# Finer-grained slot release in the GpSimd expert-row gather loop

A Trainium2 kernel in raw Bass, reviewed for correctness before it was run.

## The reference

~~~python
import math
import jax
import jax.numpy as jnp
from jax import lax
import numpy as np
D_MODEL = 1024
BATCH = 1
SEQ = 256
DEPTH = 1
DEC_BATCH = 8
DEC_SEQ = 16
PAST_LEN = 128
CHUNK = 64
D_MIX = D_MODEL
D_MLSTM = D_MIX // 2
H_M = 4
DH_M = D_MLSTM // H_M
D_ATT = D_MIX - D_MLSTM
H_A = 8
DH_A = D_ATT // H_A
H_IDX = 8
D_IDX = 64
TOPK_MAX = 256
N_BUCKETS = 32
MAX_DIST = 128
N_KEYS = 128
N_EXPERTS = N_KEYS * N_KEYS
PEER_HEADS = 8
D_PKEY = 256
PEER_TOPK = 16
PEER_BLOCK = 128
EPS = 1e-6
IN_SIZES = (D_MLSTM, D_MLSTM, D_MLSTM, D_MLSTM, H_M, H_M,
            D_ATT, D_ATT, D_ATT, H_IDX * D_IDX, D_IDX, H_IDX)
D_IN = sum(IN_SIZES)
kernel_name = 'hybrid_mlstm_dsa_peer_stream_step'
def _split_points():
    pts, acc = [], 0
    for s in IN_SIZES[:-1]:
        acc += s
        pts.append(acc)
    return pts
def rmsnorm(x, g):
    xf = x.astype(jnp.float32)
    y = xf * lax.rsqrt(jnp.mean(xf * xf, axis=-1, keepdims=True) + EPS)
    return (y * g.astype(jnp.float32)).astype(x.dtype)
def t5_bucket(rel):
    nb = N_BUCKETS // 2
    max_exact = nb // 2
    ret = jnp.where(rel > 0, nb, 0).astype(jnp.int32)
    n = jnp.abs(rel)
    nf = jnp.maximum(n, 1).astype(jnp.float32)
    large = max_exact + (jnp.log(nf / max_exact) / math.log(MAX_DIST / max_exact)
                         * (nb - max_exact)).astype(jnp.int32)
    large = jnp.minimum(large, nb - 1)
    return ret + jnp.where(n < max_exact, n, large)
def mlstm_chunk(state, q, k, v, ig, lf):
    C, n, m = state
    L = q.shape[1]
    bt = jnp.moveaxis(jnp.cumsum(lf, axis=1), 1, 2)
    igt = jnp.moveaxis(ig, 1, 2)
    causal = jnp.tril(jnp.ones((L, L), dtype=bool))
    dmat = jnp.where(causal, bt[..., :, None] - bt[..., None, :] + igt[..., None, :], -jnp.inf)
    inter = bt + m[..., None]
    m_t = jnp.maximum(inter, jnp.max(dmat, axis=-1))
    w_intra = jnp.exp(dmat - m_t[..., None])
    w_inter = jnp.exp(inter - m_t)
    s = jnp.einsum('blhd,bshd->bhls', q, k) * w_intra
    num = (jnp.einsum('bhls,bshd->blhd', s, v)
           + jnp.einsum('bhvk,blhk->blhv', C, q) * jnp.moveaxis(w_inter, 1, 2)[..., None])
    nq = jnp.sum(s, axis=-1) + w_inter * jnp.einsum('bhk,blhk->bhl', n, q)
    denom = jnp.maximum(jnp.abs(nq), jnp.exp(-m_t))
    h = num / jnp.moveaxis(denom, 1, 2)[..., None]
    m_new = m_t[..., -1]
    wk = jnp.exp(bt[..., -1:] - bt + igt - m_new[..., None])
    decay = jnp.exp(bt[..., -1] + m - m_new)
    C_new = decay[..., None, None] * C + jnp.einsum('bhs,bshv,bshk->bhvk', wk, v, k)
    n_new = decay[..., None] * n + jnp.einsum('bhs,bshk->bhk', wk, k)
    return h, (C_new, n_new, m_new)
def mlstm_mix(q, k, v, o, ipre, fpre, state, b_i, b_f, g_hn, blocked):
    B, L, _ = q.shape
    f32 = jnp.float32
    q = q.astype(f32).reshape(B, L, H_M, DH_M)
    k = k.astype(f32).reshape(B, L, H_M, DH_M) * (DH_M ** -0.5)
    v = v.astype(f32).reshape(B, L, H_M, DH_M)
    ig = ipre.astype(f32) + b_i.astype(f32)
    lf = jax.nn.log_sigmoid(fpre.astype(f32) + b_f.astype(f32))
    if blocked:
        nc = L // CHUNK
        def to_chunks(a):
            return jnp.moveaxis(a.reshape(B, nc, CHUNK, *a.shape[2:]), 1, 0)
        def step(carry, xs):
            h_c, carry = mlstm_chunk(carry, *xs)
            return carry, h_c
        state, h = lax.scan(step, state, (to_chunks(q), to_chunks(k), to_chunks(v),
                                          to_chunks(ig), to_chunks(lf)))
        h = jnp.moveaxis(h, 0, 1).reshape(B, L, H_M, DH_M)
    else:
        h, state = mlstm_chunk(state, q, k, v, ig, lf)
    h = h * lax.rsqrt(jnp.mean(h * h, axis=-1, keepdims=True) + EPS) * g_hn.astype(f32).reshape(H_M, DH_M)
    h = h.reshape(B, L, D_MLSTM) * jax.nn.sigmoid(o.astype(f32))
    return h, state
def dsa_attend(q, qi, w, q_pos, k_all, v_all, ki_all, rel_bias, topk):
    f32 = jnp.float32
    L = k_all.shape[1]
    limit = jnp.minimum((q_pos // CHUNK + 1) * CHUNK, L)
    adm = jnp.arange(L, dtype=jnp.int32)[None, :] < limit[:, None]
    rel = jax.nn.relu(jnp.einsum('bqhd,bld->bqhl', qi, ki_all).astype(f32) * (D_IDX ** -0.5))
    iscore = jnp.einsum('bqh,bqhl->bql', w.astype(f32), rel)
    iscore = jnp.where(adm[None], iscore, -jnp.inf)
    _, idx = lax.top_k(iscore, topk)
    valid = idx < limit[None, :, None]
    k_sel = jax.vmap(lambda kb, ib: kb[ib])(k_all, idx)
    v_sel = jax.vmap(lambda vb, ib: vb[ib])(v_all, idx)
    bias = jnp.moveaxis(rel_bias[t5_bucket(idx - q_pos[None, :, None])], -1, 1)
    logits = (jnp.einsum('bqhd,bqkhd->bhqk', q, k_sel).astype(f32) * (DH_A ** -0.5)
              + bias.astype(f32))
    p = jax.nn.softmax(jnp.where(valid[:, None], logits, -jnp.inf), axis=-1)
    return jnp.einsum('bhqk,bqkhd->bqhd', p.astype(v_sel.dtype), v_sel)
def dsa_prompt(q, qi, w, k, v, ki, rel_bias):
    B, S = q.shape[:2]
    nb = S // CHUNK
    topk = min(TOPK_MAX, S // 4)
    pos = jnp.arange(S, dtype=jnp.int32).reshape(nb, CHUNK)
    def blk(a):
        return jnp.moveaxis(a.reshape(B, nb, CHUNK, *a.shape[2:]), 1, 0)
    def one(xs):
        qb, qib, wb, pb = xs
        return dsa_attend(qb, qib, wb, pb, k, v, ki, rel_bias, topk)
    out = lax.map(one, (blk(q), blk(qi), blk(w), pos))
    return jnp.moveaxis(out, 0, 1).reshape(B, S, D_ATT)
def peer(x, w_pq, subkeys, pu, pv):
    f32 = jnp.float32
    T = x.shape[0]
    qp = (x @ w_pq).reshape(T, PEER_HEADS, 2, D_PKEY // 2)
    s = jnp.einsum('thcd,hcnd->thcn', qp, subkeys).astype(f32)
    s1, i1 = lax.top_k(s[:, :, 0], PEER_TOPK)
    s2, i2 = lax.top_k(s[:, :, 1], PEER_TOPK)
    cand = (s1[..., :, None] + s2[..., None, :]).reshape(T, PEER_HEADS, PEER_TOPK * PEER_TOPK)
    cidx = (i1[..., :, None] * N_KEYS + i2[..., None, :]).reshape(T, PEER_HEADS, PEER_TOPK * PEER_TOPK)
    top_s, sel = lax.top_k(cand, PEER_TOPK)
    eidx = jnp.take_along_axis(cidx, sel, axis=-1)
    g = jax.nn.softmax(top_s, axis=-1)
    u = pu[eidx]
    vv = pv[eidx]
    a = jax.nn.gelu(jnp.einsum('thkd,td->thk', u, x).astype(f32))
    return jnp.einsum('thk,thkd->td', (g * a).astype(vv.dtype), vv).astype(x.dtype)
def peer_tokens(x, w_pq, subkeys, pu, pv, blocked):
    if blocked:
        T = x.shape[0]
        out = lax.map(lambda xb: peer(xb, w_pq, subkeys, pu, pv),
                      x.reshape(T // PEER_BLOCK, PEER_BLOCK, x.shape[-1]))
        return out.reshape(T, x.shape[-1])
    return peer(x, w_pq, subkeys, pu, pv)
def layer_forward(x, mstate, past, norm_mix, w_in, b_i, b_f, g_hn, w_out,
                  norm_ffn, w_pq, subkeys, pu, pv, rel_bias):
    B, L, D = x.shape
    blocked = past is None
    xn = rmsnorm(x, norm_mix)
    (m_q, m_k, m_v, m_o, m_i, m_f, a_q, a_k, a_v, i_q, i_k, i_w) = jnp.split(
        jnp.einsum('bld,de->ble', xn, w_in), _split_points(), axis=-1)
    h_m, mstate = mlstm_mix(m_q, m_k, m_v, m_o, m_i, m_f, mstate, b_i, b_f, g_hn, blocked)
    q = a_q.reshape(B, L, H_A, DH_A)
    k = a_k.reshape(B, L, H_A, DH_A)
    v = a_v.reshape(B, L, H_A, DH_A)
    qi = i_q.reshape(B, L, H_IDX, D_IDX)
    w = i_w.astype(jnp.float32) * (H_IDX ** -0.5)
    if blocked:
        h_a = dsa_prompt(q, qi, w, k, v, i_k, rel_bias)
    else:
        pk, pvv, pki = past
        k_all = jnp.concatenate([pk, k.astype(pk.dtype)], axis=1)
        v_all = jnp.concatenate([pvv, v.astype(pvv.dtype)], axis=1)
        ki_all = jnp.concatenate([pki, i_k.astype(pki.dtype)], axis=1)
        q_pos = pk.shape[1] + jnp.arange(L, dtype=jnp.int32)
        topk = min(TOPK_MAX, k_all.shape[1] // 4)
        h_a = dsa_attend(q, qi, w, q_pos, k_all, v_all, ki_all, rel_bias, topk).reshape(B, L, D_ATT)
    mix = jnp.concatenate([h_m.astype(x.dtype), h_a.astype(x.dtype)], axis=-1)
    h = x + jnp.einsum('ble,ed->bld', mix, w_out)
    hn = rmsnorm(h, norm_ffn)
    y = h + peer_tokens(hn.reshape(B * L, D), w_pq, subkeys, pu, pv, blocked).reshape(B, L, D)
    return y, (k, v, i_k), mstate
def setup_inputs(seed: int = 0) -> dict:
    key = jax.random.key(seed)
    ks = jax.random.split(key, 24)
    f32 = jnp.float32
    def nrm(k, shape, s):
        return jax.random.normal(k, shape, f32) * s
    return {
        'x_prompt': nrm(ks[0], (BATCH, SEQ, D_MODEL), 1.0),
        'x_sample': nrm(ks[1], (DEC_BATCH, DEC_SEQ, D_MODEL), 1.0),
        'cache_k': nrm(ks[2], (DEPTH, DEC_BATCH, PAST_LEN, H_A, DH_A), 1.0),
        'cache_v': nrm(ks[3], (DEPTH, DEC_BATCH, PAST_LEN, H_A, DH_A), 1.0),
        'cache_kidx': nrm(ks[4], (DEPTH, DEC_BATCH, PAST_LEN, D_IDX), 1.0),
        'state_C': nrm(ks[5], (DEPTH, DEC_BATCH, H_M, DH_M, DH_M), 0.3),
        'state_n': nrm(ks[6], (DEPTH, DEC_BATCH, H_M, DH_M), 0.3),
        'state_m': nrm(ks[7], (DEPTH, DEC_BATCH, H_M), 0.5),
        'norm_mix': 1.0 + nrm(ks[8], (DEPTH, D_MODEL), 0.02),
        'w_in': nrm(ks[9], (DEPTH, D_MODEL, D_IN), D_MODEL ** -0.5),
        'b_igate': nrm(ks[10], (DEPTH, H_M), 0.1),
        'b_fgate': jnp.linspace(3.0, 6.0, H_M, dtype=f32)[None, :] + nrm(ks[11], (DEPTH, H_M), 0.1),
        'g_headnorm': 1.0 + nrm(ks[12], (DEPTH, D_MLSTM), 0.02),
        'w_out': nrm(ks[13], (DEPTH, D_MIX, D_MODEL), D_MIX ** -0.5),
        'norm_ffn': 1.0 + nrm(ks[14], (DEPTH, D_MODEL), 0.02),
        'w_peer_q': nrm(ks[15], (DEPTH, D_MODEL, PEER_HEADS * D_PKEY), D_MODEL ** -0.5),
        'peer_subkeys': nrm(ks[16], (DEPTH, PEER_HEADS, 2, N_KEYS, D_PKEY // 2), (D_PKEY // 2) ** -0.5),
        'peer_u': nrm(ks[17], (DEPTH, N_EXPERTS, D_MODEL), D_MODEL ** -0.5),
        'peer_v': nrm(ks[18], (DEPTH, N_EXPERTS, D_MODEL), 0.5),
        'rel_bias': nrm(ks[19], (N_BUCKETS, H_A), 0.5),
        'norm_final': 1.0 + nrm(ks[20], (D_MODEL,), 0.02),
    }
def reference(x_prompt, x_sample, cache_k, cache_v, cache_kidx, state_C, state_n, state_m,
              norm_mix, w_in, b_igate, b_fgate, g_headnorm, w_out, norm_ffn,
              w_peer_q, peer_subkeys, peer_u, peer_v, rel_bias, norm_final):
    f32 = jnp.float32
    y_p, y_s = x_prompt, x_sample
    pk, pv, pki, pC, pn, pm = [], [], [], [], [], []
    sk, sv, ski, sC, sn, sm = [], [], [], [], [], []
    for l in range(DEPTH):
        lw = (norm_mix[l], w_in[l], b_igate[l], b_fgate[l], g_headnorm[l], w_out[l],
              norm_ffn[l], w_peer_q[l], peer_subkeys[l], peer_u[l], peer_v[l], rel_bias)
        b = y_p.shape[0]
        zero = (jnp.zeros((b, H_M, DH_M, DH_M), f32), jnp.zeros((b, H_M, DH_M), f32),
                jnp.zeros((b, H_M), f32))
        y_p, (k_, v_, ki_), (c_, n_, m_) = layer_forward(y_p, zero, None, *lw)
        pk.append(k_)
        pv.append(v_)
        pki.append(ki_)
        pC.append(c_.astype(state_C.dtype))
        pn.append(n_.astype(state_n.dtype))
        pm.append(m_.astype(state_m.dtype))
        mst = (state_C[l].astype(f32), state_n[l].astype(f32), state_m[l].astype(f32))
        y_s, (k_, v_, ki_), (c_, n_, m_) = layer_forward(
            y_s, mst, (cache_k[l], cache_v[l], cache_kidx[l]), *lw)
        sk.append(k_)
        sv.append(v_)
        ski.append(ki_)
        sC.append(c_.astype(state_C.dtype))
        sn.append(n_.astype(state_n.dtype))
        sm.append(m_.astype(state_m.dtype))
    y_prompt = rmsnorm(y_p, norm_final)
    y_sample = rmsnorm(y_s, norm_final)
    new_k_prompt = jnp.stack(pk)
    new_v_prompt = jnp.stack(pv)
    new_kidx_prompt = jnp.stack(pki)
    new_C_prompt = jnp.stack(pC)
    new_n_prompt = jnp.stack(pn)
    new_m_prompt = jnp.stack(pm)
    new_k_sample = jnp.stack(sk)
    new_v_sample = jnp.stack(sv)
    new_kidx_sample = jnp.stack(ski)
    new_C_sample = jnp.stack(sC)
    new_n_sample = jnp.stack(sn)
    new_m_sample = jnp.stack(sm)
    return (y_prompt, y_sample, new_k_prompt, new_v_prompt, new_kidx_prompt,
            new_C_prompt, new_n_prompt, new_m_prompt,
            new_k_sample, new_v_sample, new_kidx_sample,
            new_C_sample, new_n_sample, new_m_sample)
_drawn_inputs = setup_inputs
def setup_inputs(seed=0):
    import zlib
    import numpy as np
    out = dict(_drawn_inputs(seed))
    spreads = {}
    factors = {}
    for name, (base, spread) in spreads.items():
        noise = np.random.default_rng([zlib.crc32(name.encode()), seed]).standard_normal(out[name].shape)
        drawn = base * np.exp(spread * noise) if base else spread * noise
        out[name] = jnp.asarray(drawn.astype(out[name].dtype))
    for name, factor in factors.items():
        out[name] = (out[name] * factor).astype(out[name].dtype)
    return out
~~~

## The kernel before

This version passed the check below.

Parts that the change does not touch are left out, as marked.

~~~python
from contextlib import ExitStack
import concourse.bass as bass
from concourse import mybir
F32 = mybir.dt.float32
U32 = mybir.dt.uint32
ALU = mybir.AluOpType
ACT = mybir.ActivationFunctionType
AX = mybir.AxisListType
P = 128
DM = 1024
KC = DM // P
NT = 3
T = NT * P
PROMPT = 256
HM, DH = 4, 128
HA, DA = 8, 64
JP = HA // 2
NB, LS = 8, 16
PAST = 128
LK = PAST + LS
DX = DH + 1
TOPK_P, TOPK_S = 64, 36
NSUB = 128
HC = 16
PK = 16
HK = 8 * PK
EPS = 1e-6
NEG = -1e30
TAKEN = -3e38
WS = 144
SLOTS = 8
HALF = SLOTS // 2
ROUNDS = HK // SLOTS
BANKS = 6
ORDER = (2, 0, 1)
# ... lines 36 to 87 left out
def encoder_kernel(nc, d):
# ... lines 89 to 91 left out
    CC, NCONST = const_columns()
    with ExitStack() as ctx:
        arena = ctx.enter_context(nc.sbuf_tensor("arena", [P, 52992], F32))
        ps = ctx.enter_context(nc.psum_tensor("ps", [P, 8, 512], F32))
        def sem(name):
            return ctx.enter_context(nc.semaphore(name))
# ... lines 98 to 113 left out
        XR, XN, MIX, RING, CONST = 0, 3072, 6144, 9216, 21504
# ... lines 115 to 120 left out
        R_R, R_LF, R_TMP, R_MT, R_MP, R_G, R_WIN, R_WK = row
        wslot = [at(RING + 4096 * i, KC, 512) for i in range(3)]
        w_small = at(RING, KC, WS)
        KT = at(RING, JP, NB, LK)
        V = at(RING + 4608, NB, 512)
# ... lines 126 to 159 left out
        AB = 29440
# ... lines 161 to 168 left out
        MB = AB + 7552
# ... lines 170 to 179 left out
        CT = at(MB + 11158, HM, NB, DX)
        CP = at(MB + 15286, HM, DX)
# ... lines 182 to 184 left out
        TB = at(MB + 2560, HA, 384)
# ... lines 186 to 194 left out
        L = at(MB + 11664, NB, LK)
# ... lines 196 to 200 left out
        PB = AB + 9216
# ... lines 202 to 211 left out
        sel = at(o + 896, 8, PK).bitcast(U32)
        sela = at(o + 1024, HK).bitcast(U32)
        selb = at(o + 1152, HK).bitcast(U32)
        selaf = at(o + 1280, 8, PK)
        selbf = at(o + 1408, 8, PK)
        e1 = at(o + 1536, 8, PK)
        e2 = at(o + 1664, 8, PK)
        gates = at(o + 1792, NT, 8, PK)
        eidx = at(o + 2176, NT, HK).bitcast(U32)
        aslot = at(o + 2560, SLOTS)
        gslot = at(o + 2568, SLOTS)
        wslot_e = at(o + 2576, SLOTS)
        isl = [at(o + 2584 + HALF * g, HALF).bitcast(U32) for g in range(2)]
        pad = at(o + 2592, 1)
        diag = at(o + 2600, SLOTS, P)
        o += 2600 + SLOTS * P
        slot_at = [RING + 2 * DM * i for i in range(6)] + [XN, o]
        slots = [at(a, 2 * DM) for a in slot_at]
        filled_s = sem("psum_filled")
        read_v = sem("psum_read_by_vector")
        read_a = sem("psum_read_by_scalar")
        x_in = sem("x_in")
        con_in = sem("constants_in")
        rows_in = sem("row_constants_in")
        bias_in = sem("relative_bias_in")
        w_in = [sem(f"weights_in_{i}") for i in range(3)]
        cache_in = sem("cache_in")
        state_in = sem("state_in")
        gffn_in = sem("ffn_gains_in")
        subk_in = sem("subkeys_in")
        bvec_out = sem("bias_vector_out")
        tb_in = sem("bias_table_in")
        out_s = sem("outputs_out")
        state_out = sem("state_out")
        v_chain = sem("vector_chain")
        a_chain = sem("scalar_chain")
        p_chain = sem("gpsimd_chain")
        ss1 = sem("square_sums")
        sq1 = sem("roots")
        xs_ok = sem("x_scaled")
        gate_a = sem("gate_scalar_steps")
        gate_v = sem("gate_vector_steps")
        mv_ones = sem("value_ones")
        zeros_p = sem("zeros_by_gpsimd")
        wexp_in = sem("exponents_masked")
        wexp_ok = sem("weights_exponentiated")
        pT_ok = sem("weighted_scores")
        qd_ok = sem("stream_queries")
        vw_ok = sem("weighted_values")
        wkm_ok = sem("stream_weights")
        ct_ok = sem("state_decayed")
        ml_done = sem("mlstm_heads_done")
        hnorm_ok = sem("heads_normed")
        cn_ok = sem("new_state_ready")
        av_mat = sem("indexer_spread_ready")
        rel_ok = sem("stream_relu_ready")
        negs_ok = sem("selection_ready")
        kbd_ok = sem("block_keys_ready")
        kt_ok = sem("stream_keys_ready")
        pn0_ok = sem("stream_probs_zeroed")
        sm_in = sem("softmax_shifted")
        sm_ex = sem("softmax_exponentiated")
        pS_ok = sem("stream_probs_ready")
        relu_used = sem("relu_used")
        pP_ok = sem("prompt_probs_ready")
        mix_ok = sem("mix_ready")
        h_ok = sem("h_ready")
        hn_ok = sem("hn_ready")
        idx_ok = sem("experts_ready")
        isl_ok = sem("index_slots_ready")
        landed = [sem(f"row_landed_{s}") for s in range(SLOTS)]
        used = sem("rows_used")
        a_ok = sem("dots_ready")
        ge_ok = sem("gelus_ready")
        w_ok = sem("expert_weights_ready")
        diag_ok = sem("diagonals_ready")
        acc_read = sem("tile_sum_read")
        y_ok = sem("y_ready")
        def n_read(name, eng):
            return sum(e == eng for _, e in plan[:index[name] + 1])
        def filled(eng, name):
            eng.wait_ge(filled_s, index[name] + 1)
        def was_read(eng, name):
            e = plan[index[name]][1]
            eng.wait_ge(read_v if e == "V" else read_a, n_read(name, e))
        def bank(name):
            return ps[:, index[name] % BANKS, :]
        last_job = {0: "iw", 1: "mq3", 2: "mk3", 3: "mv2", 4: "mo2", 5: "aq3", 6: "ak3", 7: "av2", 8: "iq3",
                    9: "y20", 10: "y21", 11: "qp3", 12: "qp7", 13: "qp11", 14: "qp15"}
        block = ctx.enter_context(nc.Block())
        @block.sync
        def _(sp):
            def load_w(c):
                if c >= 3:
                    filled(sp, last_job[c - 3])
                if c == 0:
                    sp.dma_start(w_small, d["w_small"]).then_inc(w_in[0], 16)
                elif c < 9:
                    sp.dma_start(wslot[c % 3], d["w_in"][c - 1]).then_inc(w_in[c % 3], 16)
                elif c < 11:
                    sp.dma_start(wslot[c % 3], d["w_out"][c - 9]).then_inc(w_in[c % 3], 16)
                else:
                    sp.dma_start(wslot[c % 3], d["w_pq"][c - 11]).then_inc(w_in[c % 3], 16)
            sp.dma_start(xr, d["x"].rearrange("(t p) n -> p t n", p=P)).then_inc(x_in, 16)
            load_w(0)
            load_w(1)
            filled(sp, "bvec")
            load_w(2)
            for c in range(3, 9):
                load_w(c)
            filled(sp, "iq3")
            for j in range(JP):
                sp.dma_start(KT[:, j, :, 0:PAST], d["cache_k"][:, j]).then_inc(cache_in, 16)
            sp.dma_start(V, d["cache_v"]).then_inc(cache_in, 16)
            sp.dma_start(kiT2[:, :, 0:PAST], d["cache_kidx"]).then_inc(cache_in, 16)
            was_read(sp, "ik2")
            sp.dma_start(d["new_kidx"], ikT2[0:DA, :]).then_inc(out_s, 16)
            was_read(sp, "ak3")
            sp.dma_start(d["new_k"], akT).then_inc(out_s, 16)
            was_read(sp, "av2")
            sp.dma_start(d["new_v"], av).then_inc(out_s, 16)
            sp.wait_ge(gate_v, 6)
            sp.dma_start(d["new_m"], mtl).then_inc(out_s, 16)
            sp.wait_ge(cn_ok, HM)
            sp.dma_start(d["new_C_s"], CT).then_inc(state_out, 16)
            sp.dma_start(d["new_C_p"], CP).then_inc(state_out, 16)
            was_read(sp, "bvec")
            sp.dma_start(d["scratch"][:, :, 0:511], over(bvec, 1, P)).then_inc(bvec_out, 16)
            sp.wait_ge(bvec_out, 16)
            sp.wait_ge(state_out, 32)
            sp.wait_ge(ml_done, 1)
            sp.dma_start(TB, bass.AP(d["scratch"].tensor, 127, [[511, P], [512 * P, HA], [1, 384]])).then_inc(tb_in, 16)
            for h in range(HA):
                sp.dma_start(arena[LS * h:LS * h + LS, MB + 5632:MB + 5632 + LK],
                             bass.AP(d["scratch"].tensor, 512 * P * h + 127, [[511, LS], [1, LK]])).then_inc(tb_in, 16)
            filled(sp, "oS1")
            for c in range(9, 14):
                load_w(c)
            filled(sp, "y21")
            sp.dma_start(subk, d["subkeys"]).then_inc(subk_in, 16)
            load_w(14)
            for n, t in enumerate(ORDER):
                sp.wait_ge(y_ok, n + 1)
                sp.dma_start(d["y"][P * t:P * t + P, :], xr[:, t, :]).then_inc(out_s, 16)
            sp.wait_ge(out_s, 16 * (4 + NT))
        @block.gpsimd
        def _(pool):
            chain = [0]
            def link(ins):
                chain[0] += 1
                ins.then_inc(p_chain, 1)
                pool.wait_ge(p_chain, chain[0])
            nc.gpsimd.memset(qbd, 0.0)
            nc.gpsimd.memset(qibd, 0.0).then_inc(zeros_p, 1)
            nc.gpsimd.memset(mv1[:, :, :, DH:DX], 1.0).then_inc(mv_ones, 1)
            was_read(pool, "xT21")
            filled(pool, "xT21")
            nc.gpsimd.memset(qdf, 0.0).then_inc(zeros_p, 1)
            pool.wait_ge(mv_ones, 1)
            was_read(pool, "mv2")
            pool.wait_ge(wkm_ok, 1)
            pool.wait_ge(state_in, 16)
            for h in range(HM):
                if h:
                    filled(pool, f"CN{h - 1}2")
                for t in range(2):
                    nc.gpsimd.tensor_tensor(vw[:, NB + t, :], mv1[:, t, h, :],
                                            cols[:, 2, t, h:h + 1].broadcast_to([P, DX]), ALU.mult)
                nc.gpsimd.tensor_tensor(vw[:, 0:NB, :], over(mv1[:, 2, h, :], 1, NB),
                                        over(wkm[:, h, :], 2, DX), ALU.mult).then_inc(vw_ok, 1)
                filled(pool, f"NUM{h}")
                was_read(pool, "decay")
                nc.gpsimd.tensor_tensor(CT[:, h], CT[:, h], over(decb[:, h, :], 2, DX), ALU.mult).then_inc(ct_ok, 1)
            pool.wait_ge(ml_done, 1)
            pool.wait_ge(state_out, 32)
            nc.gpsimd.memset(kbd, 0.0)
            nc.gpsimd.memset(pnf, 0.0).then_inc(pn0_ok, 1)
            link(nc.gpsimd.memset(ikbd, 0.0))
            was_read(pool, "ik2")
            was_read(pool, "ak3")
            pool.wait_ge(cache_in, 16 * (JP + 2))
            nc.gpsimd.tensor_copy(KT[:, :, :, PAST:LK],
                                  akT[:, :, PROMPT:T].rearrange("p j (b t) -> p j b t", b=NB))
            nc.gpsimd.tensor_copy(kiT2[:, :, PAST:LK],
                                  ikT2[:, PROMPT:T].rearrange("p (b t) -> p b t", b=NB)).then_inc(kt_ok, 1)
            pool.wait_ge(kt_ok, 1)
            for e in range(2):
                r = slice(64 * e, 64 * e + 64)
                link(nc.gpsimd.tensor_copy(ikbd[r, e, :], ikT2[r, 0:PROMPT]))
                nc.gpsimd.tensor_copy(kbd[r, :, e, :], akT[r, :, 0:PROMPT]).then_inc(kbd_ok, 1)
                pool.wait_ge(kbd_ok, e + 1)
            def gather(n, t, i, first):
                done = n * ROUNDS + i
                for g in range(2):
                    if not first:
                        pool.wait_ge(used, done * SLOTS - SLOTS + HALF * g + HALF)
                    nc.gpsimd.tensor_copy(isl[g], eidx[:, t, bass.ds(i * SLOTS + HALF * g, HALF)]).then_inc(isl_ok, 1)
                    pool.wait_ge(isl_ok, done * 2 + g + 1)
                    nc.gpsimd.tensor_tensor(pad, pad, pad, ALU.mult)
                    for s in range(HALF):
                        nc.gpsimd.indirect_dma_start(
                            slots[HALF * g + s], None, d["peer_uv"],
                            bass.IndirectOffsetOnAxis(ap=isl[g][:, s:s + 1], axis=0)).then_inc(landed[HALF * g + s], 16)
            for n, t in enumerate(ORDER):
                pool.wait_ge(idx_ok, n + 1)
                if n == 0:
                    link(nc.gpsimd.memset(pad, 0.0))
                    gather(n, t, 0, True)
                with pool.Fori(int(n == 0), ROUNDS) as i:
                    gather(n, t, i, False)
        @block.scalar
        def _(act):
            chain = [0]
            def link(ins):
                chain[0] += 1
                ins.then_inc(a_chain, 1)
                act.wait_ge(a_chain, chain[0])
            act.dma_start(at(CONST, NCONST), d["consts"]).then_inc(con_in, 16)
            act.dma_start(gmix, d["g_mix"]).then_inc(con_in, 16)
            act.dma_start(onehot, d["onehot"]).then_inc(bias_in, 16)
            act.dma_start(relb, d["rel_bias"]).then_inc(bias_in, 16)
            act.dma_start(at(hs_lo, 1282, parts=HM), d["rowconsts"]).then_inc(rows_in, 16)
            act.dma_start(R_MP, d["m_prev"]).then_inc(rows_in, 16)
            act.dma_start(CT, d["state_C"]).then_inc(state_in, 16)
            act.dma_start(ghn, d["g_hn"].partition_broadcast(P)).then_inc(con_in, 16)
            act.dma_start(gffn, d["g_ffn"].partition_broadcast(P)).then_inc(gffn_in, 16)
            act.dma_start(gfin, d["g_fin"].partition_broadcast(P)).then_inc(gffn_in, 16)
            act.wait_ge(ss1, 1)
            act.activation(st[:, 4:7], st[:, 0:3], ACT.Sqrt).then_inc(sq1, 1)
            def read(name, out, func=ACT.Copy, src=None, **kw):
                filled(act, name)
                act.activation(out, src, func, **kw).then_inc(read_a, 1)
            act.wait_ge(rows_in, 32)
            read("gate_i", R_R, ACT.Identity, bank("gate_i")[0:HM, 0:T], bias=bgate[:, 0:1])
            read("gate_f", R_LF, ACT.Identity, bank("gate_f")[0:HM, 0:T], bias=bgate[:, 1:2])
            was_read(act, "gate_f")
            link(act.activation(R_TMP, R_LF, ACT.Abs))
            link(act.activation(R_TMP, R_TMP, ACT.Exp, scale=-1.0))
            act.activation(R_TMP, R_TMP, ACT.Ln, bias=1.0).then_inc(gate_a, 1)
            read("ik2", ikT2, ACT.Copy, bank("ik2")[:, 0:T])
            for g in range(4):
                read(f"mq{g}", mqT[:, g, :], ACT.Copy, bank(f"mq{g}")[:, 0:T])
            for g in range(4):
                read(f"mk{g}", mkT[:, g, :], ACT.Copy, bank(f"mk{g}")[:, 0:T], scale=DH ** -0.5)
            act.wait_ge(gate_v, 5)
            link(act.activation(R_WIN, R_WIN, ACT.Exp))
            link(act.activation(R_TMP, R_MT, ACT.Exp, scale=-1.0))
            act.activation(R_WK, R_WK, ACT.Exp).then_inc(gate_a, 1)
            for t in range(NT):
                read(f"mo{t}", mo[:, t, :], ACT.Exp, bank(f"mo{t}"), scale=-1.0)
            for g in range(4):
                read(f"ak{g}", akT[:, g, :], ACT.Copy, bank(f"ak{g}")[:, 0:T])
            read("winter", winb, ACT.Copy, bank("winter"))
            was_read(act, "cols")
            for h in range(HM):
                act.wait_ge(wexp_in, h + 1)
                a = arg[:, h % 2, :]
                act.activation(a[:, 0:256], a[:, 0:256], ACT.Exp, bias=cols[:, 0, 0, h:h + 1])
                act.activation(a[:, 256:384], a[:, 256:384], ACT.Exp, bias=cols[:, 0, 1, h:h + 1])
                act.activation(a[:, 384:512], a[:, 384:512], ACT.Exp, bias=cols[:, 0, 2, h:h + 1]).then_inc(wexp_ok, 1)
            act.wait_ge(ss1, 2)
            act.activation(st[:, 12:24], st[:, 0:12], ACT.Sqrt).then_inc(sq1, 1)
            for t in range(NT):
                read(f"hmT{t}", mixT[:, 0:4, P * t:P * t + P], ACT.Copy,
                     bank(f"hmT{t}").rearrange("p (c t) -> p c t", c=4))
            act.wait_ge(sm_in, 1)
            act.activation(L, L, ACT.Exp).then_inc(sm_ex, 1)
            for i in range(2):
                read(f"pTp{i}", pTp[:, 4 * i:4 * i + 4, :], ACT.Copy,
                     bank(f"pTp{i}").rearrange("p (b t) -> p b t", b=4))
            for i in range(2):
                read(f"pTn{i}", pTn[:, 4 * i:4 * i + 4, :], ACT.Copy,
                     bank(f"pTn{i}").rearrange("p (b t) -> p b t", b=4))
            for q in range(2):
                nk = P * (q + 1)
                for j in range(JP):
                    n = q * JP + j
                    if n >= 2:
                        act.wait_ge(relu_used, n - 1)
                    read(f"rp{q}{j}", relbuf[:, n % 2, 0:2 * nk], ACT.Relu, bank(f"rp{q}{j}")[:, 0:2 * nk])
                act.wait_ge(sm_in, 2 + q)
                act.activation(at(Lpf, HA * nk), at(Lpf, HA * nk), ACT.Exp).then_inc(sm_ex, 1)
                for i in range(2 * (q + 1)):
                    k, hh = divmod(i, 2)
                    read(f"pp{q}{i}", pTb[:, k, 4 * hh:4 * hh + 4, :], ACT.Copy,
                         bank(f"pp{q}{i}").rearrange("p (h t) -> p h t", h=4))
            act.wait_ge(ss1, 3)
            act.activation(st[:, 4:7], st[:, 0:3], ACT.Sqrt).then_inc(sq1, 1)
            for t in range(NT):
                for i in range(2):
                    read(f"hnT{t}{i}", xnT[:, 4 * i:4 * i + 4, P * t:P * t + P], ACT.Copy,
                         bank(f"hnT{t}{i}").rearrange("p (c t) -> p c t", c=4))
            for i in range(HC):
                read(f"qp{i}", qpT[:, i, :], ACT.Copy, bank(f"qp{i}")[:, 0:T])
            def gate_exp(n, t):
                act.wait_ge(sm_in, 4 + n)
                act.activation(gates[:, t], gates[:, t], ACT.Exp).then_inc(sm_ex, 1)
            def gelus(n, i):
                for g in range(2):
                    act.wait_ge(a_ok, (n * ROUNDS + i) * 2 + g + 1)
                    c = slice(HALF * g, HALF * g + HALF)
                    act.activation(gslot[:, c], aslot[:, c], ACT.Gelu_apprx_tanh).then_inc(ge_ok, 1)
            gate_exp(0, ORDER[0])
            for n, t in enumerate(ORDER):
                if n == 0:
                    for i, step in enumerate(routing_steps()):
                        gelus(n, i)
                        if step and step[0] == "experts":
                            gate_exp(ORDER.index(step[1]), step[1])
                else:
                    with act.Fori(0, ROUNDS) as i:
                        gelus(n, i)
                act.wait_ge(ss1, 4 + n)
                act.activation(st[:, 61:62], st[:, 60:61], ACT.Sqrt).then_inc(sq1, 1)
        @block.tensor
        def _(pe):
            order = [0]
            def begin(name):
                assert index[name] == order[0], (name, order[0])
                order[0] += 1
                if index[name] >= BANKS:
                    was_read(pe, plan[index[name] - BANKS][0])
                return bank(name)
            def end(mm):
                mm.then_inc(filled_s, 1)
            mm = nc.tensor.matmul
            pe.wait_ge(con_in, 48)
            for t in range(NT):
                pe.wait_ge(xs_ok, t + 1)
                for i in range(2):
                    b = begin(f"xT{t}{i}")
                    for c in range(4):
                        k = 4 * i + c
                        last = nc.tensor.transpose(b[:, P * c:P * c + P], xs[:, t, P * k:P * k + P], ident)
                    end(last)
            b = begin("bvec")
            pe.wait_ge(bias_in, 32)
            end(mm(b[0:HA, 0:511], relb, onehot, start=True, stop=True))
            def weights(c):
                pe.wait_ge(w_in[c % 3], 16 * (c // 3 + 1))
            def featured(name, w, lo, m):
                b = begin(name)
                for k in range(KC):
                    last = mm(b[0:m, 0:T], w[:, k, lo:lo + m], xnT[:, k, :], start=k == 0, stop=k == KC - 1)
                end(last)
            def by_token(name, t, w):
                b = begin(name)
                for k in range(KC):
                    last = mm(b, xnT[:, k, P * t:P * t + P], w[:, k, :], start=k == 0, stop=k == KC - 1)
                end(last)
            was_read(pe, "xT21")
            weights(0)
            featured("gate_i", w_small, P, HM)
            featured("gate_f", w_small, P + HM, HM)
            featured("ik2", w_small, 0, P)
            b = begin("iw")
            for t in range(NT):
                for k in range(KC):
                    last = mm(b[:, HA * t:HA * t + HA], xnT[:, k, P * t:P * t + P], w_small[:, k, P + 8:P + 16],
                              start=k == 0, stop=k == KC - 1)
            end(last)
            for c, names in ((1, "mq"), (2, "mk"), (3, "mv"), (4, "mo"), (5, "aq"), (6, "ak"), (7, "av"), (8, "iq")):
                weights(c)
                if names in ("mv", "mo", "av"):
                    for t in range(NT):
                        by_token(f"{names}{t}", t, wslot[c % 3])
                else:
                    for g in range(4):
                        featured(f"{names}{g}", wslot[c % 3], P * g, P)
            pe.wait_ge(rows_in, 32)
            pe.wait_ge(gate_a, 2)
            b = begin("cols")
            for q, r in enumerate((R_R, R_TMP, R_WK)):
                for t in range(NT):
                    lo = (q * NT + t) * HM
                    last = nc.tensor.transpose(b[:, lo:lo + HM], r[:, P * t:P * t + P], ident[0:HM, 0:HM])
            end(last)
            b = begin("winter")
            for h in range(HM):
                last = mm(b[:, P * h:P * h + P], headsel[:, h, :], R_WIN[:, PROMPT:T], start=True, stop=True)
            end(last)
            b = begin("decay")
            for h in range(HM):
                last = mm(b[:, NB * h:NB * h + NB], headsel[:, h, :], R_WIN[:, PROMPT + LS - 1:T:LS],
                          start=True, stop=True)
            end(last)
            was_read(pe, "mk3")
            for t in range(NT):
                b = begin(f"mkt{t}")
                for h in range(HM):
                    last = nc.tensor.transpose(b[:, P * h:P * h + P], mkT[:, h, P * t:P * t + P], ident)
                end(last)
            def g_rows(h):
                b = begin(f"G{h}")
                end(mm(b[:, 0:T], headsel[:, h, :], R_G, start=True, stop=True))
            g_rows(0)
# ... lines 608 to 649 left out
            def per_stream(name, lhs, rhs_of, add_mask):
                for i in range(3):
                    b = begin(f"{name}{i}")
                    for s in range(3 * i, min(NB, 3 * i + 3)):
# ... lines 654 to 656 left out
                        for j in range(JP):
                            last = mm(o[32 * j:32 * j + 32, :], lhs[:, j, s].rearrange("p a t -> p (a t)"), rhs_of(j, s),
                                      start=not add_mask, stop=True, skip_group_check=True)
                    end(last)
            per_stream("ri", qibd, lambda j, s: kiT2[:, s, :], False)
# ... lines 662 to 742 left out
            def scores(t, i):
# ... lines 744 to 747 left out
                end(last)
            def weigh(n, i, first, final):
                for s in range(SLOTS):
                    pe.wait_ge(diag_ok, (n * ROUNDS + i) * SLOTS + s + 1)
                    for half in range(2):
                        last = mm(ps[:, BANKS + half, :], diag[:, s, :], slots[s][:, DM + 512 * half:DM + 512 * half + 512],
                                  start=first and s == 0, stop=final and s == SLOTS - 1, skip_group_check=True)
                    last.then_inc(used, 1)
            for t in ORDER[:2]:
                for i in range(4):
# ... lines 758 to 772 left out
        def _(dve):
            chain = [0]
            v = nc.vector
            def link(ins):
                chain[0] += 1
                ins.then_inc(v_chain, 1)
                dve.wait_ge(v_chain, chain[0])
            def done(ins):
                ins.then_inc(read_v, 1)
            dve.wait_ge(x_in, 16)
# ... lines 783 to 791 left out
            for t in range(NT):
                for i in range(2):
                    filled(dve, f"xT{t}{i}")
                    done(v.tensor_tensor(xnT[:, 4 * i:4 * i + 4, P * t:P * t + P],
                                         bank(f"xT{t}{i}").rearrange("p (c t) -> p c t", c=4),
                                         over(gmix[:, 4 * i:4 * i + 4], 2, P), ALU.mult))
            filled(dve, "bvec")
            done(v.tensor_copy(bvec, bank("bvec")[0:HA, 0:511]))
            filled(dve, "iw")
            done(v.tensor_scalar(iw, bank("iw")[:, 0:NT * HA].rearrange("p (t h) -> p t h", t=NT),
                                 HA ** -0.5 * DA ** -0.5, None, ALU.mult))
            dve.wait_ge(rows_in, 32)
# ... lines 804 to 820 left out
            for t in range(NT):
                filled(dve, f"mv{t}")
                done(v.tensor_copy(mv1[:, t, :, 0:DH], bank(f"mv{t}").rearrange("p (h d) -> p h d", h=HM)))
            def queries(name, g, qT, q_bd):
                b = bank(f"{name}{g}")
                filled(dve, f"{name}{g}")
                v.tensor_copy(qT[:, g, :], b[:, 0:PROMPT])
                for e in range(2):
                    r = slice(64 * e, 64 * e + 64)
                    last = v.tensor_copy(q_bd[r, g, :, e, :], b[r, PROMPT:T].rearrange("p (b t) -> p b t", b=NB))
                done(last)
            dve.wait_ge(zeros_p, 1)
            for g in range(4):
                queries("aq", g, aqT, qbd)
            for t in range(NT):
                filled(dve, f"av{t}")
                done(v.tensor_copy(av[:, t, :], bank(f"av{t}")))
            for g in range(4):
                queries("iq", g, iqT, qibd)
            filled(dve, "cols")
            done(v.tensor_copy(cols, bank("cols")[:, 0:36].rearrange("p (q t h) -> p q t h", q=3, t=NT)))
            was_read(dve, "cols")
            v.tensor_tensor(wkm, over(cols[:, 2, 2, :], 2, NB), over(blk, 1, HM), ALU.mult).then_inc(wkm_ok, 1)
            filled(dve, "decay")
            done(v.tensor_copy(decb, bank("decay")[:, 0:32].rearrange("p (h b) -> p h b", h=HM)))
            for t in range(NT):
                filled(dve, f"mkt{t}")
                done(v.tensor_copy(mk_tok[:, t], bank(f"mkt{t}").rearrange("p (h d) -> p h d", h=HM)))
            def exponents(h):
                filled(dve, f"G{h}")
                b, a = bank(f"G{h}"), arg[:, h % 2, :]
                for lo, src in ((0, b[:, 0:256]), (256, b[:, P:256]), (384, b[:, 256:384])):
                    n = src.shape[1]
                    last = v.scalar_tensor_tensor(a[:, lo:lo + n], src, -1.0, tri[:, lo:lo + n], ALU.mult, ALU.add)
                    if lo < 384:
                        last.then_inc(wexp_part, 1)
                done(last)
                was_read(dve, f"G{h}")
                v.engine_nop().then_inc(wexp_in, 1)
            wexp_part = sem("exponent_parts")
            exponents(0)
            for h in range(HM):
# ... lines 863 to 865 left out
                dve.wait_ge(wexp_ok, h + 1)
                done(v.tensor_tensor(pT[:, h % 2, :], bank(f"ST{h}"), arg[:, h % 2, :], ALU.mult))
                was_read(dve, f"ST{h}")
                v.engine_nop().then_inc(pT_ok, 1)
# ... lines 870 to 880 left out
                link(v.reciprocal(st[:, 30:33], st[:, 27:30]))
                done(v.tensor_tensor(hbuf[:, :, h, :], b[:, :, 0:DH], over(st[:, 30:33], 2, DH), ALU.mult))
                dve.wait_ge(ct_ok, h + 1)
                for i in range(3):
# ... lines 885 to 889 left out
                    if i == 2:
                        last = v.tensor_copy(CP[:, h, :], b[:, 2 * DX:3 * DX])
                    done(last)
                was_read(dve, f"CN{h}2")
                v.engine_nop().then_inc(cn_ok, 1)
# ... lines 895 to 913 left out
            filled(dve, "wht")
            done(v.tensor_copy(wht, bank("wht")[:, 0:NB]))
            was_read(dve, "wht")
            for i in range(3):
                filled(dve, f"ri{i}")
                b = bank(f"ri{i}")
                for s in range(3 * i, min(NB, 3 * i + 3)):
                    lo = LK * (s - 3 * i)
                    last = v.tensor_scalar(rel[:, s, :], b[:, lo:lo + LK], 0.0, wht[:, s:s + 1], ALU.max, ALU.mult)
                done(last)
            top8 = st[:, 48:56]
            def keep_top(n, k):
# ... lines 926 to 932 left out
            filled(dve, "isc")
            done(v.tensor_copy(work[:, 0:LK], bank("isc")[:, 0:LK]))
            was_read(dve, "isc")
            keep_top(LK, TOPK_S)
            v.engine_nop().then_inc(negs_ok, 1)
            dve.wait_ge(tb_in, 16 * (1 + HA))
            for i in range(3):
                filled(dve, f"lg{i}")
                n = min(3, NB - 3 * i)
                done(v.scalar_tensor_tensor(L[:, 3 * i:3 * i + n, :],
                                            bank(f"lg{i}")[:, 0:n * LK].rearrange("p (s l) -> p s l", s=n),
                                            DA ** -0.5, over(biasS, 1, n), ALU.mult, ALU.add))
# ... lines 945 to 954 left out
            def attended(name, i, lo, n):
                filled(dve, name)
                for e in range(2):
# ... lines 958 to 963 left out
                    else:
                        src = bank(name)[r, :].rearrange("p (j a t) -> p j a t", j=2, a=2)
                        last = v.tensor_copy(mixT[r, 4 + 2 * i:6 + 2 * i, lo:lo + P], src[:, :, e, :])
                done(last)
            for i in range(2):
                attended(f"oS{i}", i, PROMPT, LS)
            for q in range(2):
# ... lines 971 to 982 left out
                for j in range(JP):
                    filled(dve, f"lp{q}{j}")
                    done(v.scalar_tensor_tensor(Lp[:, 2 * j:2 * j + 2, :],
                                                bank(f"lp{q}{j}")[:, 0:2 * nk].rearrange("p (a l) -> p a l", a=2),
                                                DA ** -0.5, TB[:, 2 * j:2 * j + 2, P * (1 - q):P * (1 - q) + nk],
# ... lines 988 to 999 left out
            for t in range(NT):
                for i in range(2):
                    filled(dve, f"y{t}{i}")
                    c = slice(512 * i, 512 * i + 512)
                    done(v.tensor_tensor(xr[:, t, c], xr[:, t, c], bank(f"y{t}{i}"), ALU.add))
            was_read(dve, "y21")
            for t in range(NT):
# ... lines 1007 to 1031 left out
            SI, SF, SL = PB + 6144 + 256, PB + 6144 + 512, PB + 6144 + 896
            AFF, EF = PB + 6144 + 1280, PB + 6144 + 1536
            sv = svals.rearrange("p (h c) k -> p h c k", c=2)
            def route_subkeys(t, i):
                filled(dve, f"sc{t}{i}")
                b = bank(f"sc{t}{i}")
                r = range(4 * i, 4 * i + 4)
                done(top16([svals[:, c, :] for c in r], [sidx[:, c, :] for c in r],
                           [b[:, P * c:P * c + P] for c in range(4)], [sw[:, c, :] for c in r]))
            def route_pairs(t, h0):
# ... lines 1042 to 1072 left out
            def experts(n, t, i):
                for g in range(2):
                    s0 = HALF * g
                    c = slice(s0, s0 + HALF)
                    for s in range(s0, s0 + HALF):
                        dve.wait_ge(landed[s], (n * ROUNDS + i) * 16 + 16)
                        last = v.tensor_tensor_reduce(slots[s][:, 0:DM], slots[s][:, 0:DM], hn[:, t, :], 1.0, 0.0,
                                                      ALU.mult, ALU.add, aslot[:, s:s + 1])
                    last.then_inc(a_ok, 1)
                    dve.wait_ge(ge_ok, (n * ROUNDS + i) * 2 + g + 1)
                    v.tensor_tensor(wslot_e[:, c], gslot[:, c], gflat[:, t, bass.ds(i * SLOTS + s0, HALF)],
                                    ALU.mult).then_inc(w_ok, 1)
                    dve.wait_ge(w_ok, (n * ROUNDS + i) * 2 + g + 1)
                    for s in range(s0, s0 + HALF):
                        v.tensor_scalar(diag[:, s, :], ident, wslot_e[:, s:s + 1], None, ALU.mult).then_inc(diag_ok, 1)
            def finish(n, t):
                dve.wait_ge(used, HK * (n + 1))
                v.tensor_tensor(xr[:, t, 0:512], xr[:, t, 0:512], ps[:, BANKS, :], ALU.add)
                link(v.tensor_tensor(xr[:, t, 512:1024], xr[:, t, 512:1024], ps[:, BANKS + 1, :], ALU.add))
# ... lines 1092 to 1159 left out
def kernel(x_prompt, x_sample, cache_k, cache_v, cache_kidx, state_C, state_n, state_m,
# ... lines 1161 to 1165 left out
    A = np.asarray
# ... lines 1167 to 1200 left out
    for name, a in arrays.items():
        a = np.ascontiguousarray(a)
        feed["in_" + name] = a
        d[name] = nc.dram_tensor("in_" + name, a.shape, mybir.dt.from_np(a.dtype), kind="ExternalInput").ap()
    for name, shape in outs.items():
        d[name] = nc.dram_tensor("out_" + name, shape, F32, kind="ExternalOutput").ap()
    d["scratch"] = nc.dram_tensor("scratch", (HA, P, 512), F32).ap()
# ... lines 1208 to 1223 left out
~~~

## The change

The gather loop refills eight expert-row slots per round, and it used to hold each half of four slots until the matmuls had consumed the whole half. The new version copies the next indices as soon as the diagonals of the previous round's half exist, because by then the earlier gathers of that half have landed and no longer read their index slot. Each row's gather then waits only for the matmul that used that one slot, so row traffic restarts sooner. The small `pad` operation that stood between the last wait and the gathers moves in front of every gather.

~~~diff
--- before.py
+++ after.py
@@ -403,13 +403,15 @@
             def gather(n, t, i, first):
                 done = n * ROUNDS + i
                 for g in range(2):
                     if not first:
-                        pool.wait_ge(used, done * SLOTS - SLOTS + HALF * g + HALF)
+                        pool.wait_ge(diag_ok, done * SLOTS - SLOTS + HALF * g + HALF)
                     nc.gpsimd.tensor_copy(isl[g], eidx[:, t, bass.ds(i * SLOTS + HALF * g, HALF)]).then_inc(isl_ok, 1)
                     pool.wait_ge(isl_ok, done * 2 + g + 1)
-                    nc.gpsimd.tensor_tensor(pad, pad, pad, ALU.mult)
                     for s in range(HALF):
+                        if not first:
+                            pool.wait_ge(used, done * SLOTS - SLOTS + HALF * g + s + 1)
+                        nc.gpsimd.tensor_tensor(pad, pad, pad, ALU.mult)
                         nc.gpsimd.indirect_dma_start(
                             slots[HALF * g + s], None, d["peer_uv"],
                             bass.IndirectOffsetOnAxis(ap=isl[g][:, s:s + 1], axis=0)).then_inc(landed[HALF * g + s], 16)
             for n, t in enumerate(ORDER):
~~~

## The check

The check is the build for the chip, then a run in the instruction-level simulator with its race detector on. The run must end, and the outputs must be finite and agree with the reference within bounds. The ways it can end:

A. it passes
B. a data race: two accesses to the same memory (SBUF, PSUM or DRAM) that nothing orders, a PSUM bank conflict among them
C. a semaphore race: a wait that different increments can meet, or an increment or clear that is not ordered with a wait and can change what the wait sees
D. deadlock or hang: instructions wait on each other for ever, whether the build finds the cycle, the simulator stops, or the run times out
E. NaN or inf turns up in an output or on the way
F. wrong values: finite, but they differ from the reference by more than the check allows
G. a read of memory that was never written or still holds another tile's data, or an access out of bounds
H. the build refuses the kernel: no space, an operand or instruction that the hardware rules do not allow, or a check of the builder such as low-precision accumulation
I. the chip stops the program with an error

## The review, before the run

The change touches `gather` on the GpSimd queue only. The buffers at stake are `isl`, `slots`, `diag` and `pad`; the semaphores are `diag_ok`, `used`, `isl_ok` and `landed`.

**Counts.** With `done = n * ROUNDS + i`, the previous round leaves `diag_ok` and `used` at `8*(done-1) + k + 1` after slot k.
- The `diag_ok` wait asks for `8*done - 8 + 4g + 4`, the last slot of half g in the previous round.
- The `used` wait asks for `8*done - 8 + 4g + s + 1`, exactly the slot to be refilled.
- For done = 1, g = 1, s = 2 that is 7, the seventh matmul pair.
- At tile changes done = 16 and 32 carry on without a gap. The first round is peeled with `first=True`, and `Fori(int(n == 0), ROUNDS)` starts at 1 only there.

**`isl[g]` overwritten early.** The old gathers read it until they complete. DVE waits on `landed[s]` for all four slots of the half before any `diag` of that half increments `diag_ok`. The chain gather, `landed`, DVE, `diag_ok`, Pool orders the overwrite. Safe.

**`slots`.** DVE's in-place `tensor_tensor_reduce` precedes that slot's diagonal, PE waits for the diagonal, and `last.then_inc(used, 1)` follows both half matmuls. Pool waits for that very count before the new gather. Other slots do not overlap. Safe.

**`diag` and `landed`.** DVE rewrites `diag[:, s, :]` only after the new `landed[s]`, which now follows `used` for slot s. One gather per slot is in flight, so the multiples of 16 stay unambiguous. Safe.

**Deadlock.** Pool's `diag_ok` and `used` waits in round r concern only round r-1, whose eight gathers are already issued. DVE, ScalarE and PE can finish that round without Pool, and `finish` waits on other engines only for `used` and `sq1`. No cycle.

**Semaphore race.** `diag_ok` is incremented only by DVE and `used` only by PE, both in order. A second waiter on `diag_ok` is harmless.

**Build.** The loop gains several register-valued wait expressions. PE already has eight distinct `diag_ok` waits per round, so this looks affordable.

**Values.** Index columns, axis and destinations are unchanged. `pad` is zeroed before use, so its product stays zero.

**`pad`, the place that deserves the least trust.** `tensor_tensor(pad, pad, pad, ALU.mult)` reads and writes the same column.
- Before, it ran once per half. Between two of them stood a Pool `tensor_copy` with `then_inc(isl_ok, 1)` and a wait on that count. That copy's in-order completion also covered the earlier `pad` write.
- Now four run per half, separated only by an indirect gather and a wait on `used`. That `used` count comes from PE work of the previous round and says nothing about the `pad` operation just issued.
- In the peeled first round, the four have no wait between them at all. None of them increments a semaphore.
- So the second `pad` operation reads and rewrites a column whose previous write nothing has confirmed.

The rest of the kernel orders this kind of same-engine dependency explicitly: `link(nc.gpsimd.memset(pad, 0.0))`, the `mv_ones` wait on Pool's own memset, the linked `R_TMP` steps on ScalarE, and `w_ok` on DVE. That pattern suggests that the detector does not accept program order alone.

The counter-argument is that each Q7 core handles its own 16 partitions in order. The Trainium skill's "GPSIMD Engine Reference" warns only about a Pool instruction reading partitions that a different core wrote. A detector that models this would accept the repeated `pad`, and the values cannot go wrong either way. No line in the code closes the suspicion, however.

Chances: A 38%, B 50%, C 2%, D 3%, E 1%, F 2%, G 1%, H 3%, I 0%.

Forecast: B.

## The result

The version failed with a data race.

~~~text
RaceCondition: Single-core race (core 0)
READ(arena) without proper synchronization with prior op WRITE(arena) which is Pool instruction #37, but this READ is only synchronized with Pool instructions through #36.
Prior Instruction I-187 :  PL TensorTensor wait:S[index_slots_ready]>=1 out=[dt.float32@arena_set+47392:[[52992, 128], [1, 1]]] in=[dt.float32@arena_set+47392:[[52992, 128], [1, 1]], dt.float32@arena_set+47392:[[52992, 128], [1, 1]]] op=AluOpType.mult 
Current Instruction I-191 :  PL TensorTensor out=[dt.float32@arena_set+47392:[[52992, 128], [1, 1]]] in=[dt.float32@arena_set+47392:[[52992, 128], [1, 1]], dt.float32@arena_set+47392:[[52992, 128], [1, 1]]] op=AluOpType.mult 
~~~

## The repair

A later version passed the same check. Against the failing version:

~~~diff
--- before.py
+++ after.py
@@ -216,21 +216,21 @@
         selbf = at(o + 1408, 8, PK)
         e1 = at(o + 1536, 8, PK)
         e2 = at(o + 1664, 8, PK)
         gates = at(o + 1792, NT, 8, PK)
         eidx = at(o + 2176, NT, HK).bitcast(U32)
         aslot = at(o + 2560, SLOTS)
         gslot = at(o + 2568, SLOTS)
         wslot_e = at(o + 2576, SLOTS)
         isl = [at(o + 2584 + HALF * g, HALF).bitcast(U32) for g in range(2)]
-        pad = at(o + 2592, 1)
-        diag = at(o + 2600, SLOTS, P)
-        o += 2600 + SLOTS * P
+        pad = at(o + 2592, 1 + SLOTS)
+        diag = at(o + 2608, SLOTS, P)
+        o += 2608 + SLOTS * P
         slot_at = [RING + 2 * DM * i for i in range(6)] + [XN, o]
         slots = [at(a, 2 * DM) for a in slot_at]
         filled_s = sem("psum_filled")
         read_v = sem("psum_read_by_vector")
         read_a = sem("psum_read_by_scalar")
         x_in = sem("x_in")
         con_in = sem("constants_in")
         rows_in = sem("row_constants_in")
         bias_in = sem("relative_bias_in")
@@ -404,26 +404,27 @@
                 done = n * ROUNDS + i
                 for g in range(2):
                     if not first:
                         pool.wait_ge(diag_ok, done * SLOTS - SLOTS + HALF * g + HALF)
                     nc.gpsimd.tensor_copy(isl[g], eidx[:, t, bass.ds(i * SLOTS + HALF * g, HALF)]).then_inc(isl_ok, 1)
                     pool.wait_ge(isl_ok, done * 2 + g + 1)
                     for s in range(HALF):
                         if not first:
                             pool.wait_ge(used, done * SLOTS - SLOTS + HALF * g + s + 1)
-                        nc.gpsimd.tensor_tensor(pad, pad, pad, ALU.mult)
+                        k = 1 + HALF * g + s
+                        nc.gpsimd.tensor_tensor(pad[:, k:k + 1], pad[:, 0:1], pad[:, 0:1], ALU.mult)
                         nc.gpsimd.indirect_dma_start(
                             slots[HALF * g + s], None, d["peer_uv"],
                             bass.IndirectOffsetOnAxis(ap=isl[g][:, s:s + 1], axis=0)).then_inc(landed[HALF * g + s], 16)
             for n, t in enumerate(ORDER):
                 pool.wait_ge(idx_ok, n + 1)
                 if n == 0:
-                    link(nc.gpsimd.memset(pad, 0.0))
+                    link(nc.gpsimd.memset(pad[:, 0:1], 0.0))
                     gather(n, t, 0, True)
                 with pool.Fori(int(n == 0), ROUNDS) as i:
                     gather(n, t, i, False)
         @block.scalar
         def _(act):
             chain = [0]
             def link(ins):
                 chain[0] += 1
                 ins.then_inc(a_chain, 1)
~~~

## Which parts matter

Each of these was run through the same check:

- only the part of the repair at lines 225 to 227 (from `pad = at(o + 2592, 1)`) of the failing version: failed with a data race, as before
- only the part of the repair at lines 413 to 413 (from `nc.gpsimd.tensor_tensor(pad, pad, pad, ALU.mult)`) of the failing version: was refused by the build ("IndexError: slice (Some(1), Some(2), None) for dimension 1 is out of range [0, 1] for [128, 1] /   line 1211, in kernel: encoder_kernel(nc, d) /   line 357, in encoder_kernel: @block.gpsimd")
- only the part of the repair at lines 420 to 420 (from `link(nc.gpsimd.memset(pad, 0.0))`) of the failing version: failed with a data race, as before
- the repair without its part at lines 225 to 227 (from `pad = at(o + 2592, 1)`) of the failing version: was refused by the build ("IndexError: slice (Some(1), Some(2), None) for dimension 1 is out of range [0, 1] for [128, 1] /   line 1211, in kernel: encoder_kernel(nc, d) /   line 357, in encoder_kernel: @block.gpsimd")
- the repair without its part at lines 413 to 413 (from `nc.gpsimd.tensor_tensor(pad, pad, pad, ALU.mult)`) of the failing version: failed with a data race, as before
- the repair without its part at lines 420 to 420 (from `link(nc.gpsimd.memset(pad, 0.0))`) of the failing version: passed the check

## Why

**The fault.** The change moved `nc.gpsimd.tensor_tensor(pad, pad, pad, ALU.mult)` into `for s in range(HALF):`. It now runs four times per half instead of once. Each copy reads and writes the same column, none increments a semaphore, and within a half nothing waits for one before the next is issued.

**The message, traced.**
- The prior instruction I-187 carries `wait:S[index_slots_ready]>=1`. The code waits for `done * 2 + g + 1`, which is 1 only for `done = 0`, `g = 0`. So I-187 is the `pad` operation for `s = 0` in the peeled round, `gather(n, t, 0, True)`.
- With `first=True` the `used` wait is skipped, so the operation for `s = 1` has no wait at all. I-191 is printed without one, and the prior write that the message names is I-187. That fits `s = 1`.
- I-187 is Pool instruction #37, and the reader is synchronized only through #36. The Pool instruction issued just before I-187 is the `tensor_copy` into `isl[0]`, whose `isl_ok` increment Pool waits for. So #36 is most plausibly that copy. Its completion cannot cover an instruction issued after it.

**Why the earlier version passed.** It had one `pad` operation per half. Before the next one came another `tensor_copy(...).then_inc(isl_ok, 1)` and a wait for it. A wait on that later Pool instruction covers the `pad` write before it.

**The loop rounds.** There the `used` wait stands between two `pad` operations, but it counts PE work of the previous round and does not cover the `pad` operation just issued. The run stopped in the peeled round, so it does not show what the checker says of the four in-place `pad` operations per half in the loop.

**The repair.** Two parts carry it.
- The new line at 413 reads `pad[:, 0:1]` and writes `pad[:, k:k + 1]` with `k = 1 + HALF * g + s`, which is 1 to 8. Column 0 is written once, by the linked memset, so no `pad` operation reads what another has just written. Column k is rewritten only a round later, after two further `isl_ok` waits that cover the old write.
- Lines 225 to 227 give `pad` nine columns, 2592 to 2600. `diag` began at 2600, so it moves to 2608; otherwise `k = 8` would share its first column. Widening `pad` without moving `diag` was not run.

The runs of parts agree. Lines 225 to 227 alone still race, because the operation is still `pad` onto `pad`. Line 413 alone is refused by the build, because `pad` has one column. The repair without either part fails in the matching way.

Line 420 has nothing to do with the cure. Alone it leaves the race, and without it the repair passes, since a linked memset of all nine columns serves as well.

This is a cure: the dependency between successive operations is gone, and no check has been switched off. The other new waits, `diag_ok` before the index copy and `used` per slot, stay in the passing version.

**Not settled.** The message shows that the `pad` operation carried a semaphore wait, but no run shows whether the gathers need it in front of them. The effect on speed is not shown either.

## On a chip

Probably only the checker objects: the linked memset makes `pad` zero, zero times zero is zero in any order, and no printed line uses `pad` for anything else. The stale-read hazard in the Trainium skill's "GPSIMD Engine Reference" concerns partitions written by a different core, whereas here each core reads its own partitions. No chip run is shown.

## The review in hindsight

The forecast was right, and for the right line. The deciding step was: "In the peeled first round, the four have no wait between them at all. None of them increments a semaphore." The message shows exactly that: I-191 has no wait, and the write before it is one instruction past what Pool had synchronized with.

The comparison with the old version was also sound. The `isl_ok` copy and its wait had covered the single `pad` operation per half.

What stayed open was whether the detector accepts program order on GpSimd. The review inferred that it does not from the kernel's own habits, `link(nc.gpsimd.memset(pad, 0.0))` among them, and left 38% for a pass on the argument that each core works on its own partitions. The run settles it for this case: for the checker, a Pool read of what the Pool `pad` operation before it wrote needed a wait that covers that write, even on the same partitions.

For the places it called safe, `isl`, `slots`, `diag` and the counts of `diag_ok` and `used`, the accesses and waits are unchanged in the version that passed; only the addresses of `diag` and of the last slot move, by eight columns.

## What to carry to other kernels

When an instruction is moved into an inner loop, check it against its own previous trip. Ask which wait lies after the earlier copy's issue and covers its completion, and test a peeled first round separately, since its waits may be skipped. A dummy operation is checked like any other: in the run above an in-place GpSimd operation repeated without a semaphore counted as a race although its value never changes. Reading from a constant column and writing a separate column for each of the eight slots removed the dependency between successive operations without adding a wait; each column is reused only a round later, after existing waits that cover its old write.
